# Mixture-of-experts item loop: emitting the first-item preparation only in the two widest row classes, with a floor on the class bounds

A Trainium2 kernel in raw Bass, reviewed for correctness before it was run.

## The reference

~~~python
import jax, jax.numpy as jnp
from jax import lax
import numpy as np
D_MODEL = 1024
BATCH = 1
SEQ = 1024
DEPTH = 1
MEM_LEN = 256
MLA_HEADS = 8
MLA_NOPE = 64
MLA_ROPE = 32
MLA_V = 64
MLA_Q_RANK = 256
MLA_KV_RANK = 128
FOX_HEADS = 8
FOX_HEAD_DIM = 64
MIX_WIDTH = MLA_HEADS * MLA_V + FOX_HEADS * FOX_HEAD_DIM
IN_COLS = MLA_Q_RANK + MLA_KV_RANK + MLA_ROPE + 3 * FOX_HEADS * FOX_HEAD_DIM + FOX_HEADS
X_HEADS = 4
X_HEAD_DIM = D_MODEL // X_HEADS
N_EXPERTS = 32
TOP_K = 4
D_EXPERT = D_MODEL
SWIGLU_LIMIT = 7.0
SWIGLU_ALPHA = 1.702
ROPE_THETA = 10000.0
Q_BLOCK = 128
EPS = 1e-6
kernel_name = "hymba_mla_fox_memxattn_moe"
def rmsnorm(x, g):
    xf = x.astype(jnp.float32)
    y = xf * lax.rsqrt(jnp.mean(xf * xf, axis=-1, keepdims=True) + EPS)
    return (y * g.astype(jnp.float32)).astype(x.dtype)
def rope(x, pos):
    half = x.shape[-1] // 2
    inv = ROPE_THETA ** (-jnp.arange(half, dtype=jnp.float32) / half)
    ang = pos.astype(jnp.float32)[:, None] * inv[None, :]
    cos = jnp.cos(ang).astype(x.dtype)
    sin = jnp.sin(ang).astype(x.dtype)
    x1, x2 = x[..., :half], x[..., half:]
    return jnp.concatenate([x1 * cos - x2 * sin, x2 * cos + x1 * sin], axis=-1)
def causal_block_attention(q, k, v, scale, log_decay=None):
    B, H, S, Dk = q.shape
    nb = S // Q_BLOCK
    q_blocks = q.reshape(B, H, nb, Q_BLOCK, Dk).transpose(2, 0, 1, 3, 4)
    key_pos = jnp.arange(S)
    if log_decay is None:
        xs = (jnp.arange(nb), q_blocks)
    else:
        c_blocks = log_decay.reshape(B, H, nb, Q_BLOCK).transpose(2, 0, 1, 3)
        xs = (jnp.arange(nb), q_blocks, c_blocks)
    def one_block(args):
        i, qi = args[0], args[1]
        s = jnp.einsum('bhqd,bhkd->bhqk', qi, k, preferred_element_type=jnp.float32) * scale
        if log_decay is not None:
            s = s + args[2][..., :, None] - log_decay.astype(jnp.float32)[:, :, None, :]
        q_pos = i * Q_BLOCK + jnp.arange(Q_BLOCK)
        mask = key_pos[None, :] <= q_pos[:, None]
        s = jnp.where(mask, s, jnp.finfo(jnp.float32).min)
        p = jax.nn.softmax(s, axis=-1)
        return jnp.einsum('bhqk,bhkd->bhqd', p.astype(v.dtype), v)
    out = lax.map(one_block, xs)
    return out.transpose(1, 2, 0, 3, 4).reshape(B, H, S, v.shape[-1])
def hybrid_mixer(hn, w_in, q_norm, w_q_up, kv_norm, w_kv_up, b_forget, g_out_mla, g_out_fox, w_o):
    B, S, _ = hn.shape
    proj = hn @ w_in
    fw = FOX_HEADS * FOX_HEAD_DIM
    cuts = list(np.cumsum([MLA_Q_RANK, MLA_KV_RANK, MLA_ROPE, fw, fw, fw]))
    q_lat, kv_lat, k_pe, fq, fk, fv, f_logit = jnp.split(proj, cuts, axis=-1)
    pos = jnp.arange(S)
    q = (rmsnorm(q_lat, q_norm) @ w_q_up).reshape(B, S, MLA_HEADS, MLA_NOPE + MLA_ROPE).transpose(0, 2, 1, 3)
    q_mla = jnp.concatenate([q[..., :MLA_NOPE], rope(q[..., MLA_NOPE:], pos)], axis=-1)
    kv = (rmsnorm(kv_lat, kv_norm) @ w_kv_up).reshape(B, S, MLA_HEADS, MLA_NOPE + MLA_V).transpose(0, 2, 1, 3)
    k_rope = rope(k_pe[:, None, :, :], pos)
    k_mla = jnp.concatenate([kv[..., :MLA_NOPE], jnp.broadcast_to(k_rope, (B, MLA_HEADS, S, MLA_ROPE))], axis=-1)
    v_mla = kv[..., MLA_NOPE:]
    o_mla = causal_block_attention(q_mla, k_mla, v_mla, (MLA_NOPE + MLA_ROPE) ** -0.5)
    heads = lambda t: t.reshape(B, S, FOX_HEADS, FOX_HEAD_DIM).transpose(0, 2, 1, 3)
    log_f = jax.nn.log_sigmoid(f_logit.astype(jnp.float32) + b_forget.astype(jnp.float32))
    c = jnp.cumsum(log_f, axis=1).transpose(0, 2, 1)
    o_fox = causal_block_attention(heads(fq), heads(fk), heads(fv), FOX_HEAD_DIM ** -0.5, c)
    o_mla = o_mla.transpose(0, 2, 1, 3).reshape(B, S, MLA_HEADS * MLA_V)
    o_fox = o_fox.transpose(0, 2, 1, 3).reshape(B, S, fw)
    o = jnp.concatenate([rmsnorm(o_mla, g_out_mla), rmsnorm(o_fox, g_out_fox)], axis=-1)
    return o @ w_o
def memory_cross_attention(hn, mem, mem_norm, w_xq, w_mem_kv, w_xo):
    B, S, _ = hn.shape
    M = mem.shape[1]
    mn = rmsnorm(mem, mem_norm)
    q = (hn @ w_xq).reshape(B, S, X_HEADS, X_HEAD_DIM)
    kv = (mn @ w_mem_kv).reshape(B, M, 2, X_HEADS, X_HEAD_DIM)
    k, v = kv[:, :, 0], kv[:, :, 1]
    s = jnp.einsum('bshd,bmhd->bhsm', q, k, preferred_element_type=jnp.float32) * X_HEAD_DIM ** -0.5
    p = jax.nn.softmax(s, axis=-1)
    o = jnp.einsum('bhsm,bmhd->bshd', p.astype(v.dtype), v).reshape(B, S, D_MODEL)
    return o @ w_xo
def moe_ffn(hn, w_router, b_router, w_gate_up, b_gate_up, w_down, b_down):
    B, S, D = hn.shape
    T = B * S
    xt = hn.reshape(T, D)
    logits = (xt @ w_router).astype(jnp.float32) + b_router.astype(jnp.float32)
    top_vals, top_idx = lax.top_k(logits, TOP_K)
    gates = jax.nn.softmax(top_vals, axis=-1)
    flat_e = top_idx.reshape(-1)
    order = jnp.argsort(flat_e)
    e_sorted = flat_e[order]
    tok = order // TOP_K
    group_sizes = jnp.bincount(flat_e, length=N_EXPERTS).astype(jnp.int32)
    xs = xt[tok]
    h = lax.ragged_dot(xs, w_gate_up, group_sizes) + b_gate_up[e_sorted]
    glu = jnp.minimum(h[:, ::2], SWIGLU_LIMIT)
    lin = jnp.clip(h[:, 1::2], -SWIGLU_LIMIT, SWIGLU_LIMIT)
    act = glu * jax.nn.sigmoid(SWIGLU_ALPHA * glu) * (lin + 1.0)
    y = lax.ragged_dot(act, w_down, group_sizes) + b_down[e_sorted]
    y = y * gates.reshape(-1)[order].astype(y.dtype)[:, None]
    out = jax.ops.segment_sum(y, tok, num_segments=T)
    return out.reshape(B, S, D)
def setup_inputs(seed: int = 0) -> dict:
    key = jax.random.key(seed)
    ks = jax.random.split(key, 32)
    f32 = jnp.float32
    L = DEPTH
    nrm = lambda k, shape, fan_in: jax.random.normal(k, shape, f32) * (fan_in ** -0.5)
    gain = lambda k, shape: 1.0 + 0.02 * jax.random.normal(k, shape, f32)
    small = lambda k, shape: 0.01 * jax.random.normal(k, shape, f32)
    return {
        "x": jax.random.normal(ks[0], (BATCH, SEQ, D_MODEL), f32),
        "mem": jax.random.normal(ks[1], (BATCH, MEM_LEN, D_MODEL), f32),
        "ln_mix": gain(ks[2], (L, D_MODEL)),
        "w_in": nrm(ks[3], (L, D_MODEL, IN_COLS), D_MODEL),
        "q_norm": gain(ks[4], (L, MLA_Q_RANK)),
        "w_q_up": nrm(ks[5], (L, MLA_Q_RANK, MLA_HEADS * (MLA_NOPE + MLA_ROPE)), MLA_Q_RANK),
        "kv_norm": gain(ks[6], (L, MLA_KV_RANK)),
        "w_kv_up": nrm(ks[7], (L, MLA_KV_RANK, MLA_HEADS * (MLA_NOPE + MLA_V)), MLA_KV_RANK),
        "b_forget": jax.random.uniform(ks[8], (L, FOX_HEADS), f32, minval=1.0, maxval=4.0),
        "g_out_mla": gain(ks[9], (L, MLA_HEADS * MLA_V)),
        "g_out_fox": gain(ks[10], (L, FOX_HEADS * FOX_HEAD_DIM)),
        "w_o": nrm(ks[11], (L, MIX_WIDTH, D_MODEL), MIX_WIDTH),
        "ln_cross": gain(ks[12], (L, D_MODEL)),
        "mem_norm": gain(ks[13], (L, D_MODEL)),
        "w_xq": nrm(ks[14], (L, D_MODEL, D_MODEL), D_MODEL),
        "w_mem_kv": nrm(ks[15], (L, D_MODEL, 2 * D_MODEL), D_MODEL),
        "w_xo": nrm(ks[16], (L, D_MODEL, D_MODEL), D_MODEL),
        "ln_ffn": gain(ks[17], (L, D_MODEL)),
        "w_router": nrm(ks[18], (L, D_MODEL, N_EXPERTS), D_MODEL),
        "b_router": small(ks[19], (L, N_EXPERTS)),
        "w_gate_up": nrm(ks[20], (L, N_EXPERTS, D_MODEL, 2 * D_EXPERT), D_MODEL),
        "b_gate_up": small(ks[21], (L, N_EXPERTS, 2 * D_EXPERT)),
        "w_down": nrm(ks[22], (L, N_EXPERTS, D_EXPERT, D_MODEL), D_EXPERT),
        "b_down": small(ks[23], (L, N_EXPERTS, D_MODEL)),
        "ln_final": gain(ks[24], (D_MODEL,)),
    }
def reference(x, mem, ln_mix, w_in, q_norm, w_q_up, kv_norm, w_kv_up, b_forget, g_out_mla, g_out_fox, w_o,
              ln_cross, mem_norm, w_xq, w_mem_kv, w_xo, ln_ffn, w_router, b_router, w_gate_up, b_gate_up,
              w_down, b_down, ln_final):
    h = x
    for l in range(DEPTH):
        h = h + hybrid_mixer(rmsnorm(h, ln_mix[l]), w_in[l], q_norm[l], w_q_up[l], kv_norm[l], w_kv_up[l],
                             b_forget[l], g_out_mla[l], g_out_fox[l], w_o[l])
        h = h + memory_cross_attention(rmsnorm(h, ln_cross[l]), mem, mem_norm[l], w_xq[l], w_mem_kv[l], w_xo[l])
        h = h + moe_ffn(rmsnorm(h, ln_ffn[l]), w_router[l], b_router[l], w_gate_up[l], b_gate_up[l],
                        w_down[l], b_down[l])
    return rmsnorm(h, ln_final)
_drawn_inputs = setup_inputs
def setup_inputs(seed=0):
    import zlib
    import numpy as np
    out = dict(_drawn_inputs(seed))
    spreads = {}
    factors = {'ln_cross': 5.987,
     'mem_norm': 4.406,
     'b_gate_up': 39.974,
     'b_down': 45.84,
     'ln_final': 8.115,
     'ln_ffn': 5.517,
     'b_router': 6.986}
    for name, (base, spread) in spreads.items():
        noise = np.random.default_rng([zlib.crc32(name.encode()), seed]).standard_normal(out[name].shape)
        drawn = base * np.exp(spread * noise) if base else spread * noise
        out[name] = __import__('jax').numpy.asarray(drawn.astype(out[name].dtype))
    for name, factor in factors.items():
        out[name] = (out[name] * factor).astype(out[name].dtype)
    return out
~~~

## The kernel before

This version passed the check below.

Parts that the change does not touch are left out, as marked.

~~~python
from contextlib import ExitStack
import concourse.bass as bass
import numpy as np
from concourse import mybir
F32 = mybir.dt.float32
BF16 = mybir.dt.bfloat16
I32 = mybir.dt.int32
U32 = mybir.dt.uint32
ALU = mybir.AluOpType
ACT = mybir.ActivationFunctionType
AX = mybir.AxisListType.X
P = 128
EPS = 1e-6
MASKED = -1e30
class Handoff:
    def __init__(self, sem, name):
        self.full = sem(name + "_full")
        self.free = sem(name + "_free")
        self.base = 0
    def after(self, fills):
        later = object.__new__(Handoff)
        later.full, later.free, later.base = self.full, self.free, self.base + fills
        return later
def shapes(x, mem, w_q_up, w_router, w_in):
# ... lines 25 to 41 left out
    S.ITEMS = S.E + S.MORE
    S.CLASSES = 6
    return S
def build(nc, S, a, out):
    T, D, NT, KD, H, FW, E, CAP = S.T, S.D, S.NT, S.KD, S.H, S.FW, S.E, S.CAP
    ctx = ExitStack()
    with ctx:
        def sem(name):
            return ctx.enter_context(nc.semaphore(name))
        base = (nc.sbuf_base + 63) // 64 * 64
        class Region:
            def __init__(self, start, end):
                self.at, self.end = base + int(start * 1024), base + int(end * 1024)
            def __call__(self, name, shape, dt=F32):
                t = nc.alloc_sbuf_tensor_at(name, shape, dt, offset=self.at)
                size = int(np.prod(shape[1:])) * (2 if dt == BF16 else 4)
                self.at += (size + 63) // 64 * 64
                assert self.at <= self.end, (name, (self.at - base) / 1024)
                return t
        keep = Region(0, 15)
# ... lines 62 to 80 left out
        BP = 3 * S.E
# ... lines 82 to 84 left out
        CN, XN, RN = 0, 16, 24
        spent_at = keep.at
        w_r_at = keep.at
        w_r = keep("w_r", [P, KD, E])
        ident_x, mask_x = (nc.alloc_sbuf_tensor_at(n, [P, P], BF16, offset=w_r_at + 2 * P * k)
                           for k, n in enumerate(("ident_x", "mask_x")))
        rn_t_at = keep.at
        rn_t = keep("rn_t", [P, KD, P])
        spent_end = keep.at
        lg = keep("lg", [P, NT, E])
        xscale = keep("xscale", [P, NT])
        cnt = keep("cnt", [P, E])
        bounds = keep("bounds", [P, S.CLASSES], I32)
        keep.at, keep_at = spent_at, keep.at
        more = keep("more", [P, 4, E])
        NQ = S.MORE + 2
        le = keep("le", [P, NQ, E])
        le2 = keep("le2", [P, NQ, E])
        assert keep.at <= spent_end
        keep.at = keep_at
        h_res = Region(15, 47)("h_res", [P, NT, D])
        km = Region(47, 55)("km", [P, KD, S.M])
# ... lines 107 to 135 left out
        rsum = r("rsum", [P, H])
        a_end = r.at
        assert S.RO == 32
        r = Region(95, 130)
# ... lines 140 to 148 left out
        HP = H // 2
# ... lines 150 to 155 left out
        prob_t = [[r(f"prob_t{s_}{a_}", [P, NT >> s_, P]) for a_ in range(2)] for s_ in range(2)]
        assert r.at <= a_end
        r.at = a_end
        low = r("low", [P, 4 * NT])
        rs = r("rs", [P, 4 * NT])
        rr = r("rr", [P, 4 * NT])
        r = Region(27, 28)
        assert r.at >= base + 15 * 1024 + 3 * NT * P * 4
        rr_row = [r(f"rr_row{y}", [2 * NT, P]) for y in range(2)]
        r = Region(159, 167)
        q_fox, k_fox = r("q_fox", [P, T]), r("k_fox", [P, T])
        r = Region(167, 175)
        v_now = [r(f"v_now{y}", [P, NT, P]) for y in range(2)]
        r = Region(31, 47)
        q_mla, k_mla = r("q_mla", [S.DQ, 2, T]), r("k_mla", [S.DQ, 2, T])
        r = Region(191, 207)
        cneg = [r("cneg0", [P, T]), nc.alloc_sbuf_tensor_at("cneg1", [P, T], F32, offset=rn_t_at)]
        rr_all = r("rr_all", [P, T])
        square = [r(f"square{y}", [P, T]) for y in range(2)]
        MIX = D // HP
        mix_w = [Region(119, 127)("mix_w", [P, KD, MIX]), Region(63, 71)("mix_w_last", [P, KD, MIX])]
        mix_out = [[r(f"mix_out{n}_{s}", [P, S.MT, MIX]) for s in range(2)]
                   for n, r in enumerate((Region(155, 159), Region(79, 83)))]
        W_O_FIRST = 6
        w_xq = Region(175, 207)("w_xq", [P, KD, D])
        row = Region(171, 175)("row", [P, D])
        vw = Region(63, 95)("vw", [P, KD, D])
        r = Region(143, 171)
        px = r("px", [P, S.XH, S.M])
        px_t = r("px_t", [P, KD, P])
        sq_c = r("sq_c", [P, D])
        st_x = r("st_x", [P, 32])
        assert r.at <= base + 163 * 1024
        r = Region(163, 171)
        hn_t = r("hn_t", [P, KD, P])
        sq_h = nc.alloc_sbuf_tensor_at("sq_h", [P, D], F32, offset=r.at)
        qx_t = r("qx_t", [P, KD, P])
        rn = Region(95, 127)("rn", [P, NT, D])
        r = Region(127, 143)
        sum_now = r("sum_now", [P, 1])
        rstd_now = r("rstd_now", [P, 1])
        lg_now = r("lg_now", [P, E])
        val8 = r("val8", [P, 8])
        idx8 = r("idx8", [P, 8], U32)
        idxf = r("idxf", [P, 8])
        eq = r("eq", [P, S.TOP, E])
        sel = r("sel", [P, NT, E])
        sel_b = r("sel_b", [P, NT, E], BF16)
        run_b = r("run_b", [P, NT, E], BF16)
        run_all = r("run_all", [P, P], BF16)
        part = r("part", [P, NT, E])
        part_sum = r("part_sum", [P, NT])
        size, order = r("size", [P, E]), r("order", [P, E])
        size_col, order_col, where_col = (r(n, [P, 1]) for n in ("size_col", "order_col", "where_col"))
        ahead_of = r("ahead_of", [P, E])
        at_place = r("at_place", [P, E], BF16)
        spread_b = r("spread_b", [P, 2, P], BF16)
        widths = r("widths", [P, S.CLASSES - 1])
        over_b = r("over_b", [P, S.CLASSES - 1], BF16)
        WIDTHS = [P, 144, 160, 184, 208, CAP]
        assert len(WIDTHS) == S.CLASSES
        SLOTS = 6
        slots = [Region(95 + 16 * c, 111 + 16 * c)(f"slot{c}", [P, KD, 512]) for c in range(SLOTS)]
        r = Region(63, 95)
        act_t = r("act_t", [P, KD, CAP])
        y_t = r("y_t", [P, KD, CAP])
        assert r.at == base + 79 * 1024
        y_sb = r("y_sb", [P, 2, D])
        xg = r("xg", [P, 2, D])
        r = Region(47, 63)
        xe_t = r("xe_t", [P, KD, CAP])
        hot = r("hot", [P, NT, CAP], BF16)
        r = Region(191, 207)
        b_gu = r("b_gu", [P, E * 2 * KD])
        b_dn = r("b_dn", [P, E * KD])
        glu = [r(f"glu{b}", [P, CAP]) for b in range(2)]
        lin = [r(f"lin{b}", [P, CAP]) for b in range(2)]
        sig = [r(f"sig{b}", [P, CAP]) for b in range(2)]
        ix = r("ix", [P, 2, 2])
        ixs = r("ixs", [P, 4])
        ixp = r("ixp", [P, 4])
        gidx = r("gidx", [P, 2], I32)
        sidx = r("sidx", [P, 4], I32)
        share = r("share", [P, 2])
        ov = r("ov", [P, 8, NQ])
        h_out = Region(15, 47)("h_out", [P, NT, D])
        last_rows = Region(59, 63)("last_rows", [P, D])
        g_fin = r("g_fin", [P, D])
        expert_b = r("expert_b", [BP, E], BF16)
        this_b = r("this_b", [BP, P], BF16)
        b_fp = nc.alloc_sbuf_tensor_at("b_fp", [BP, D], F32, offset=base + 71 * 1024)
        b_mid = nc.alloc_sbuf_tensor_at("b_mid", [BP, D], BF16, offset=base + 75 * 1024)
        b_thrice = nc.alloc_sbuf_tensor_at("b_thrice", [P, KD, BP], F32, offset=base + 75 * 1024)
        sum_f = r("sum_f", [P, NT])
        rstd_f = r("rstd_f", [P, NT])
        sum_l, rstd_l = r("sum_l", [P, 2]), r("rstd_l", [P, 2])
        def scratch(name, shape, dt=F32):
            return nc.dram_tensor(name, shape, dt, kind="Internal").ap()
        d_q = scratch("d_q", [H, S.DQ, T])
        d_k = scratch("d_k", [H, S.DQ, T])
        d_fq = scratch("d_fq", [FW, T])
        d_fk = scratch("d_fk", [FW, T])
        d_cneg = scratch("d_cneg", [H, T])
        d_rr = scratch("d_rr", [2, 2, T])
        d_vw = scratch("d_vw", [S.XH * S.M, D])
        d_xn = scratch("d_xn", [T, D])
        d_sum = scratch("d_sum", [T, D])
        d_gate = scratch("d_gate", [T * E, 1])
        bank = [ctx.enter_context(nc.psum_tensor(f"bank{b}", [P, 512], F32)) for b in range(4)]
        wide = [ctx.enter_context(nc.psum_tensor(f"wide{b}", [P, 1024], F32)) for b in range(2)]
        pt = bank[0:2]
        pp = bank[2:4]
        def bank_u(g):
            return wide[0][:, g * 512:(g + 1) * 512]
        bank_c = wide[1]
        pp2 = [wide[0][:, 0:512], wide[0][:, 512:1024]]
        SCALE = [float(S.DQ) ** -0.5, float(S.DN) ** -0.5]
        A_ST = [(1, 2, S.DQ), (0, 3, S.DQ), (0, 5, S.DQ), (1, 4, S.DQ), (1, 1, P), (0, 2, P)]
        A_PT = [5, 4]
        def a_in_use(b, i):
            return a_pt[b].base + (1 if isinstance(i, int) and i == 0 else A_PT[b] * i)
        def a_st_use(g, i, more):
            b, k, _ = A_ST[g]
            return a_pt[b].base + A_PT[b] * i + 1 + k - (1 if g in (2, 3) and not more else 0)
        NP = 2 * NT
        B_TILES = [6, 0, 7, 1, 5, 2, 4, 3]
        assert sorted(B_TILES) == list(range(NT))
        B_PAIRS = [(y, i) for y in range(2) for i in B_TILES]
        B_ROWS = (NT, NP - 1)
        B_MIX = [(NT + 2 * (n // S.MT), n // S.MT, n % S.MT) for n in range(S.XH * S.MT)]
        assert S.XH * S.MT * P == S.XH * S.M and B_MIX[-1][0] < NP - 1
        B_VALUES = [1 if p < NT - 1 and p % 2 or p == NP - 1 else 0 for p in range(NP)]
        B_PO = [B_VALUES.count(0), B_VALUES.count(1) + S.XH]
        def b_values_use(p):
            b = B_VALUES[p]
            return b, B_VALUES[:p + 1].count(b) + (S.XH if p == NP - 1 else 0)
        def b_mix_use(hd):
            return B_VALUES[:NT].count(1) + hd + 1
        def b_groups():
            used, at_, plan, rows_ = [0, 0], 0, [], []
            def take():
                nonlocal at_
                b = at_ % 2
                at_ += 1
                used[b] += 1
                return b, used[b]
            for p, (_, i) in enumerate(B_PAIRS):
                plan.append([[take() for _ in range(i // 4 + 1)] for _ in range(2)])
                if p in B_ROWS:
# ... lines 305 to 312 left out
        def b_loop(eng, body):
            with eng.Fori(0, HP - 1) as h:
                body(h, False)
            body(HP - 1, True)
        B_PLAN, B_PLAN_ROWS, B_PT = b_groups()
# ... lines 318 to 323 left out
        ENGINES = 5
# ... lines 325 to 380 left out
        C_ITEMS = [(t, y) for y in range(2) for t in range(3)] + [(t, y) for t in range(3, NT) for y in range(2)]
        C_SUMS, C_TURN = 3, 2 * NT - 2
# ... lines 383 to 417 left out
        def further_blocks(eng, body, at_first, at_last, some=None):
            some = any_further(eng) if some is None else some
            with eng.If(some > 0):
                at_first()
                with eng.Fori(E, S.ITEMS) as i:
                    active = eng.value_load(items[0:1, 2, bass.ds(i, 1)], min_val=0, max_val=1)
                    with eng.If(active > 0):
                        body(i)
                barrier(eng, 5)
# ... lines 427 to 430 left out
        BIAS_ROWS = 2
        r_ss, r_rstd, r_rnt, r_chosen, r_ex, r_rn = (
            sem("r_ss"), sem("r_rstd"), sem("r_rnt"), sem("r_chosen"), sem("r_ex"), sem("r_rn"))
        SELECTED, PLACED, LISTED = 1, 2, 3
# ... lines 435 to 448 left out
        F_TILES = [(0, 2), (2, 6), (6, 8)]
# ... lines 450 to 456 left out
        def _(sp):
# ... lines 458 to 487 left out
            def store_qk(i):
# ... lines 489 to 499 left out
                sp.dma_start(d_cneg[:, bass.ds(i * P, P)], cneg_sb[:, :]).then_inc(a_st[6].free, 16)
            with sp.Fori(0, NT - 1) as i:
                load_x(i + 1)
                store_qk(i)
# ... lines 504 to 547 left out
            def b_loads(h, last_mix):
# ... lines 549 to 556 left out
                if last_mix:
                    load(w_o[:, W_O_FIRST:, :], rows(a["w_o"][0])[:, W_O_FIRST:, :], ld["w_o"])
            with sp.Fori(0, HP - 2) as h:
                b_loads(h, False)
            b_loads(HP - 2, True)
# ... lines 562 to 612 left out
            def sp_item(i):
                refill(i, expert_of(i))
            with sp.Fori(1, E) as i:
                sp_item(i)
            def rows_for_norm():
# ... lines 618 to 633 left out
        def _(po):
# ... lines 635 to 669 left out
            a_pre(0)
            with po.Fori(0, NT - 1) as i:
                a_latent(i)
                a_pre(i + 1)
# ... lines 674 to 697 left out
            gain(0, W_O_FIRST)
            with po.Fori(0, HP - 1) as h:
                for y in range(2):
                    po.wait_ge(b_ot, NP * h + NT * (y + 1))
# ... lines 702 to 737 left out
            r_power(0)
            with po.Fori(2, NT - 2) as i:
                x_rows(i + 2)
                r_rows(i - 2)
# ... lines 742 to 795 left out
            po.wait_ge(s_st, 16 * (NT + 1))
            with po.Fori(1, E) as i:
                shares(i - 1)
                gather(i + 1)
# ... lines 800 to 837 left out
        def _(ac):
# ... lines 839 to 907 left out
            a_pre(0)
            with ac.Fori(0, NT - 1) as i:
                a_main(i, True)
            a_main(NT - 1, False)
            arrive(ac)
            def b_exp(h, p, a_, first=False):
                y, i = B_PAIRS[p]
                L = P * (i + 1)
# ... lines 916 to 1014 left out
            x_body(0, None)
            with ac.Fori(1, NT - 1) as i:
                x_body(i, i - 1)
            x_body(NT - 1, NT - 2, False)
# ... lines 1019 to 1087 left out
            step(0, expert_at(0), None, True)
            with ac.Fori(1, E - 1) as i:
                step(i, expert_at(i), i - 1)
            step(E - 1, expert_at(E - 1), E - 2, last=True)
# ... lines 1092 to 1101 left out
        def _(pe):
# ... lines 1103 to 1199 left out
            pe.wait_ge(ld["w_in"], 80)
            with pe.Fori(0, NT - 1) as i:
                a_tile(i, True)
            a_tile(NT - 1, False)
# ... lines 1204 to 1207 left out
            def scores(h, p, a_):
                i = B_PAIRS[p][1]
                L = P * (i + 1)
# ... lines 1211 to 1221 left out
            def scores_pair(h, p):
                i = B_PAIRS[p][1]
                L = P * (i + 1)
# ... lines 1225 to 1391 left out
            pe.wait_ge(ld["w_r"], 32)
            with pe.Fori(2, NT - 2) as i:
                x_body(i, i - 1, i - 2)
            x_body(NT - 2, NT - 3, NT - 4, 1)
# ... lines 1396 to 1399 left out
            x_logits(NT - 1)
            listed = wide[1][:, 512:]
            pe.wait_ge(r_chosen, SELECTED)
            product(listed[:, 0:E], [(ones_b[:, :], run_all[:, 0:E])])
            product(listed[:, E:E + 1], [(run_all[:, :], ones_b[:, 0:1])]).then_inc(r_rank, 1)
            for t in range(NT):
                m = product(pp[1][:, t * E:(t + 1) * E],
# ... lines 1407 to 1409 left out
            for k in range(2):
                product(listed[:, (2 + k) * E:(3 + k) * E], [(spread_b[:, k, :], at_place[:, :])])
            product(listed[:, 4 * E:4 * E + S.CLASSES - 1], [(ones_b[:, :], over_b[:, :])]).then_inc(r_rank, 1)
            def if_second(n, yes, no):
                if n is None:
                    return yes()
                with pe.If(n > P):
                    yes()
                with pe.Else():
                    no()
            def e_index(i, n=None):
# ... lines 1421 to 1426 left out
                if_second(n, lambda: tokens(1, NT).then_inc(e_pt[0].full, 1),
                          lambda: tokens(1, 1).then_inc(e_pt[0].full, 1))
            def e_turn_in(i, groups, n=None):
                pe.wait_ge(e_xg, 32 * (i + 1))
                for g in groups:
# ... lines 1432 to 1499 left out
                            x.then_inc(e_dn[k % (KD - 1)].full, 1)
                    if hd == 0:
                        pe.wait_ge(b_gain, BIAS_ROWS)
                    for c0, c1, s in (((0, 512, e_rows[0].full),),
                                      ((512, 768, e_dn[1].full), (768, 1024, e_rows[1].full)))[hd]:
                        pe.matmul(wide[1][:, c0:c1], this_b[:, :], b_rows[:, c0:c1], start=False, stop=c1 % 512 == 0)\
                            .then_inc(s, 1)
                    if hd == 0:
                        turn_in()
            def rows_in(i):
                return pe.value_load(items[0:1, 1, bass.ds(i, 1)], min_val=0, max_val=CAP)
            def whole(i, before, w, n_before, later, look_ahead=None):
                pe.wait_ge(e_xt, i + 1)
                e_gate_up(i, 0, 2, w)
                e_index(i + 1, later)
                if before is not None:
                    if_second(n_before, lambda: e_turn_out(before, (0, 1)), nothing)
                e_gate_up(i, 2, 3, w)
                if before is not None:
                    if_second(n_before, lambda: e_turn_out(before, (2, 3)), no_second_rows)
                e_gate_up(i, 3, 8, w)
                e_turn_in(i + 1, (0, 1), later)
                if w == P:
                    e_rows_down(i, lambda: e_turn_in(i + 1, (2, 3), later))
                    look_ahead()
                    return
                e_down_first(i, w)
                e_turn_in(i + 1, (2, 3), later)
                e_down(i, (1, 3, 4, 5), w)
                if look_ahead is not None:
                    look_ahead()
                e_down(i, (6, 7), w)
            pe.wait_ge(r_chosen, LISTED)
            held, held_before, held_later = (
                pe.alloc_register(n) for n in ("rows_held", "rows_before", "rows_later"))
            pe.reg_mov(held_before, 0)
            pe.reg_mov(held, rows_in(0))
            pe.reg_mov(held_later, rows_in(1))
            below = []
            for c in range(S.CLASSES - 1):
                if c == 3:
                    e_index(0)
                below.append(pe.value_load(bounds[0:1, c:c + 1], min_val=0, max_val=E))
            below.append(E)
            pe.wait_ge(r_ex, 3)
            for b in range(2):
                pe.wait_ge(e_rows[b].free, e_rows[b].base + 1)
                for m in range(4 * b, 4 * b + 4):
                    x = pe.transpose(wide[1][0:BP, m * P:(m + 1) * P],
                                     b_thrice[:, m, :], ident)
                x.then_inc(e_rows[b].full, 1)
            at = pe.alloc_register("item_at")
            pe.reg_mov(at, 0)
            LEVELS = 5
            assert E <= 2 ** LEVELS
            def item(w):
                i, n, n_before = pe.snap(at), pe.snap(held), pe.snap(held_before)
                later = pe.snap(held_later)
                def look_ahead():
                    pe.reg_mov(held_before, n)
                    pe.reg_mov(held, later)
                    pe.reg_mov(held_later, rows_in(i + 2))
                with pe.If_lt(at, 1):
                    e_turn_in(0, range(4))
                whole(i, i - 1, w, n_before, later, look_ahead)
                pe.reg_mov(at, i + 1)
            def up_to(end, w, level):
                with pe.Fori(0, 2):
                    with pe.If_lt(at, end):
                        if level == 1:
                            item(w)
                        else:
                            up_to(end, w, level - 1)
            for c, w in enumerate(reversed(WIDTHS)):
                up_to(below[c], w, LEVELS)
            assert S.T * S.TOP <= E * P
            def pe_further(i):
                whole(i, None, CAP, None, None)
                e_turn_out(i, beyond=True)
            further_blocks(pe, pe_further, nothing, nothing)
        @block.vector
        def _(ve):
            def scaled(dst, src, g, k, w):
                return ve.tensor_tensor(dst, src.rearrange("p (k t) -> p k t", k=k),
                                        g.unsqueeze(2).to_broadcast([P, k, w]), ALU.mult)
            for hd in (*m_pt, *m_pp):
                ve.sem_inc(hd.free, 1)
            ve.wait_ge(ld["small"], 32)
            n = 0
            for t in range(S.MT):
                for g in range(KD // 4):
                    b = n % 2
                    ve.wait_ge(m_pt[b].full, n // 2 + 1)
                    scaled(mem_t[:, 4 * g:4 * g + 4, t * P:(t + 1) * P], pt[b][:, :], g_mem[:, 4 * g:4 * g + 4], 4, P)\
                        .then_inc(m_pt[b].free, 1)
                    ve.drain().then_inc(m_ss, 1)
                    n += 1
            n = 0
            for g in range(KD // 2):
                b = n % 2
                ve.wait_ge(m_pp[b].full, n // 2 + 1)
                ve.tensor_copy(km[:, 2 * g:2 * g + 2, :].rearrange("p k t -> p (k t)"), pp[b][:, :])\
                    .then_inc(m_pp[b].free, 1)
                n += 1
            for g in range(KD // 2):
                b = n % 2
                ve.wait_ge(m_pp[b].full, n // 2 + 1)
                ve.tensor_copy(vm_t[:, 2 * g:2 * g + 2, :].rearrange("p k t -> p (k t)"), pp[b][:, :])\
                    .then_inc(m_pp[b].free, 1)
                n += 1
            barrier(ve, 1)
            ve.wait_ge(ld["swapped"], 96)
            ve.memset(rsum[:, :], 0.0)
            def x_copies_a(i):
                for g in range(2):
                    ve.wait_ge(a_pt[g].full, a_in_use(g, i))
                    scaled(xt[:, 4 * g:4 * g + 4, :], pt[g][:, :], g_mix[:, 4 * g:4 * g + 4], 4, P)\
                        .then_inc(a_pt[g].free, 1)
                ve.drain().then_inc(a_xt, 1)
                ve.sem_inc(a_x.free, 1)
            def a_tile(i, more):
                ve.wait_ge(a_rstd, i + 1)
                ve.wait_ge(a_pp[0].full, a_pp[0].base + 2 * i + 1)
                ve.tensor_scalar(lat[:, :], pp[0][:, 0:S.LAT], rstd_a[:, bass.ds(i, 1)], None, ALU.mult)\
                    .then_inc(a_pp[0].free, 1)
                ve.drain()
                ve.tensor_tensor(fz[:, 0, :], lat[:, S.LAT - H:S.LAT], bf_row[:, :], ALU.add)
                ve.drain()
                ve.tensor_scalar(fz[:, 4, :], fz[:, 0, :], -1.0, None, ALU.mult)
                ve.drain()
# ... lines 1630 to 1672 left out
            ve.wait_ge(ld["rope"], 32)
            with ve.Fori(0, NT - 1) as i:
                a_tile(i, True)
            a_tile(NT - 1, False)
            arrive(ve)
            def row_low(h, p, a_):
                y, i = B_PAIRS[p]
                L = P * (i + 1)
# ... lines 1681 to 1786 left out
                ve.wait_ge(x_w[0].full, x_w_use(0, "L", i))
                ve.wait_ge(r_rstd, i + 1)
                apart(ve)
                ve.scalar_tensor_tensor(out=lg_now[:, :], in0=wide[1][:, 0:E], scalar=rstd[:, bass.ds(RN + i, 1)],
                                        in1=br_row[:, :], op0=ALU.mult, op1=ALU.add).then_inc(x_w[0].free, 1)
            def r_select(i):
                def tile(v, j):
                    return v[:, bass.ds(j, 1), :].rearrange("p o e -> p (o e)")
                ve.drain()
                ve.max(val8[:, :], lg_now[:, :])
                ve.drain()
                ve.max_index(idx8[:, :], val8[:, :], lg_now[:, :])
                ve.tensor_scalar(tile(lg, i), lg_now[:, :], val8[:, 0:1], None, ALU.subtract)
                ve.drain()
                ve.tensor_copy(idxf[:, :], idx8[:, :])
                ve.drain()
                ve.tensor_tensor(eq[:, :, :], iota[:, 0:E].unsqueeze(1).to_broadcast([P, S.TOP, E]),
                                 idxf[:, 0:S.TOP].unsqueeze(2).to_broadcast([P, S.TOP, E]), ALU.is_equal)
                ve.drain()
                ve.tensor_reduce(tile(sel, i), eq[:, :, :].rearrange("p j e -> p e j"), AX, ALU.add)
                ve.drain()
                ve.tensor_copy(tile(sel_b, i), tile(sel, i))
                upto = run_all[:, 0:E] if isinstance(i, int) and i == NT - 1 else tile(run_b, i + 1)
                ve.tensor_tensor(upto, tile(run_b, i), tile(sel, i), ALU.add)
                ve.drain()
            def x_body(i, before, done, more=True):
                ve.wait_ge(x_s.full, i + 1)
                ve.tensor_reduce(st_x[:, 4:4 + S.XH], wide[0][:, :].rearrange("p (h m) -> p h m", h=S.XH), AX, ALU.max)
                ve.drain()
                ve.tensor_scalar(st_x[:, 8:8 + S.XH], st_x[:, 4:4 + S.XH], xscale[:, bass.ds(i, 1)], -1.0,
                                 ALU.mult, ALU.mult)\
                    .then_inc(x_nm, 1)
                ve.wait_ge(x_p, i + 1)
                ve.reciprocal(st_x[:, 16:16 + S.XH], st_x[:, 12:12 + S.XH])
                ve.drain()
                ve.tensor_tensor(px[:, :, :], px[:, :, :],
                                 st_x[:, 16:16 + S.XH].unsqueeze(2).to_broadcast([P, S.XH, S.M]), ALU.mult)\
                    .then_inc(x_pn, 1)
                if more:
                    x_copies_in(i + 2)
                if done is not None:
                    r_copies(done)
                if before is not None:
                    x_residual(before)
                for g in range(2):
                    ve.wait_ge(x_pt[g].full, x_pt_use(g, "P", i))
                    ve.tensor_copy(px_t[:, 4 * g:4 * g + 4, :].rearrange("p k t -> p (k t)"), pt[g][:, :])\
                        .then_inc(x_pt[g].free, 1)
                ve.drain().then_inc(x_pxt, 1)
                if done is not None:
                    r_logits(done)
                    r_select(done)
            ve.memset(run_b[:, 0, :], 0.0)
            ve.memset(run_all[:, :], 0.0)
            ve.tensor_copy(spread_b[:, 0, :], pcol.to_broadcast([P, P]))
            ve.memset(shift[:, 0:E], 1.0)
            ve.memset(items[:, 2, 0:E], 1)
            for c in range(S.CLASSES - 1):
                ve.memset(widths[:, c:c + 1], float(WIDTHS[S.CLASSES - 2 - c]))
            ve.wait_ge(c_rstd, 2)
            x_copies_in(1)
            x_body(0, None, None)
            x_body(1, 0, None)
            with ve.Fori(2, NT - 2) as i:
                x_body(i, i - 1, i - 2)
            x_body(NT - 2, NT - 3, NT - 4, False)
            x_body(NT - 1, NT - 2, NT - 3, False)
            r_copies(NT - 2)
            x_residual(NT - 1)
            r_logits(NT - 2)
            r_copies(NT - 1)
            r_select(NT - 2)
            r_logits(NT - 1)
            r_select(NT - 1)
            ve.sem_inc(r_chosen, 1)
            listed = wide[1][:, 512:]
            ve.wait_ge(r_rank, 1)
            ve.tensor_scalar(size_col[:, :], listed[:, E:E + 1], float(CAP), None, ALU.min)
            ve.tensor_scalar(size[:, :], listed[:, 0:E], float(CAP), None, ALU.min)
            ve.tensor_copy(cnt[:, :], listed[:, 0:E])
            ve.drain()
            ve.scalar_tensor_tensor(out=order_col[:, :], in0=size_col[:, :], scalar=-float(E), in1=pcol,
                                    op0=ALU.mult, op1=ALU.add)
            ve.scalar_tensor_tensor(out=order[:, :], in0=size[:, :], scalar=-float(E), in1=iota[:, 0:E],
                                    op0=ALU.mult, op1=ALU.add)
            ve.drain()
            ve.tensor_scalar(ahead_of[:, :], order[:, :], order_col[:, :], None, ALU.is_lt)
            ve.tensor_copy(spread_b[:, 1, :], size_col[:, :].to_broadcast([P, P]))
            ve.tensor_scalar(over_b[:, :], widths[:, :], size_col[:, :], None, ALU.is_lt)
            ve.drain()
            ve.tensor_reduce(where_col[:, :], ahead_of[:, :], AX, ALU.add)
            ve.drain()
            ve.tensor_scalar(at_place[:, :], iota[:, 0:E], where_col[:, :], None, ALU.is_equal)
            ve.drain().then_inc(r_chosen, 1)
            ve.wait_ge(r_rank, 2)
            ve.scalar_tensor_tensor(out=key[:, :, :].rearrange("p t e -> p (t e)"), in0=pp[1][:, 0:NT * E], scalar=1.0,
                                    in1=sel[:, :, :].rearrange("p t e -> p (t e)"), op0=ALU.add, op1=ALU.mult)
            ve.wait_ge(r_rank, 3)
            ve.tensor_copy(items[:, 0:2, 0:E], listed[:, 2 * E:4 * E].rearrange("p (k e) -> p k e", k=2))
            ve.tensor_copy(bounds[:, 0:S.CLASSES - 1], listed[:, 4 * E:4 * E + S.CLASSES - 1])
            ve.drain().then_inc(r_chosen, 1)
            def expert_at(i):
                return ve.value_load(items[0:1, 0, bass.ds(i, 1)], min_val=0, max_val=E - 1)
            def one_hot(i, e, t):
                return ve.tensor_scalar(hot[:, t, :], iota, shift[:, bass.ds(i, 1)],
                                        key[:, t, bass.ds(e, 1)], ALU.add, ALU.is_equal)
            def indices(i, e):
                ve.wait_ge(e_pt[0].full, index_use(i))
                ve.tensor_copy(ix[:, :, :], pt[0][:, 0:4].rearrange("p (h c) -> p h c", h=2)).then_inc(e_pt[0].free, 1)
                ve.drain()
                ids = dict(in0=ix[:, :, 0], scalar=float(8 * T), in1=ix[:, :, 1], op0=ALU.add, op1=ALU.add)
                ve.scalar_tensor_tensor(out=gidx[:, :], **ids).then_inc(e_idx, 1)
                ve.scalar_tensor_tensor(out=ixs[:, 0:2], **ids)
                ve.drain()
                ve.scalar_tensor_tensor(out=ixs[:, 2:4], in0=ixs[:, 0:2], scalar=float(E),
                                        in1=iota[:, bass.ds(e, 1)].to_broadcast([P, 2]), op0=ALU.mult, op1=ALU.add)
                ve.drain()
            def x_copies(i, groups=range(4)):
                for g in groups:
                    b, k = g % 2, g // 2 + 1
                    ve.wait_ge(e_pt[b].full, turn_in_use(b, i, k))
                    scaled(xe_t[:, 2 * g:2 * g + 2, :], pt[b][:, :], g_ffn[:, 2 * g:2 * g + 2], 2, CAP)\
                        .then_inc(e_pt[b].free, 1)
                if groups[-1] == 3:
                    ve.drain().then_inc(e_xt, 1)
            def hots(i, e):
                for t in range(NT):
                    one_hot(i, e, t)
                ve.drain().then_inc(e_hot, 1)
            first = expert_at(0)
            hots(0, first)
            indices(0, first)
            ve.tensor_copy(ixp[:, :], ixs[:, :])
            ve.wait_ge(r_ex, 2)
            ve.tensor_tensor(part[:, :, :], part[:, :, :], sel[:, :, :], ALU.mult)
            ve.drain()
            ve.tensor_reduce(part_sum[:, :], part[:, :, :], AX, ALU.add)
            ve.drain()
            ve.reciprocal(part_sum[:, :], part_sum[:, :])
            ve.drain()
            ve.tensor_tensor(part[:, :, :], part[:, :, :], part_sum[:, :].unsqueeze(2).to_broadcast([P, NT, E]), ALU.mult)
            ve.drain().then_inc(r_gate, 1)
            x_copies(0)
            hots(1, expert_at(1))
            def step(i, e, last=False):
                follow, nxt = expert_at(i + 1), None if last else expert_at(i + 2)
                for m in range(KD):
                    b = m % 2
                    ve.wait_ge(e_gu[b].full, e_gu[b].base + 4 * i + m // 2 + 1)
                    ve.tensor_scalar(glu[b][:, :], pp[b][:, 0:CAP], b_gu[:, bass.ds(e * 2 * KD + 2 * m, 1)], 7.0,
                                     ALU.add, ALU.min).then_inc(e_glu, 1)
                    ve.tensor_scalar(lin[b][:, :], pp[b][:, CAP:2 * CAP], b_gu[:, bass.ds(e * 2 * KD + 2 * m + 1, 1)],
                                     7.0, ALU.add, ALU.min).then_inc(e_gu[b].free, 1)
                    if m % 2 == 1:
                        ve.sem_inc(e_w[m // 2].free, 1)
                    ve.drain()
                    ve.tensor_scalar(lin[b][:, :], lin[b][:, :], -7.0, 1.0, ALU.max, ALU.add)
                    ve.drain()
                    ve.tensor_tensor(lin[b][:, :], lin[b][:, :], glu[b][:, :], ALU.mult)
# ... lines 1946 to 1972 left out
            def items_beyond():
# ... lines 1974 to 2005 left out
                ve.drain()
                ve.tensor_scalar(ov[:, 4, :], ov[:, 4, :], 0.0, float(CAP), ALU.max, ALU.min)
                ve.tensor_copy(items[:, 0, E:E + NQ], ov[:, 5, :])
                ve.tensor_copy(items[:, 2, E:E + NQ], ov[:, 2, :])
# ... lines 2010 to 2017 left out
            items_beyond()
            with ve.Fori(1, E - 1) as i:
                ve_item(i)
            step(E - 1, expert_at(E - 1), True)
# ... lines 2022 to 2060 left out
def kernel(**inputs):
# ... lines 2062 to 2066 left out
    S = shapes(v["x"], v["mem"], v["w_q_up"], v["w_router"], v["w_in"])
    C = _np.ascontiguousarray
    def chunks(g):
        return g.reshape(-1, P).T
    at = _np.arange(P)
    const = [_np.eye(P), at[:, None] <= at[None, :], _np.where(at[:, None] < at[None, :], MASKED, 0.0),
             _np.tile(_np.arange(S.CAP), (P, 1)), at[:, None]]
# ... lines 2074 to 2079 left out
    E, KD, D = S.E, S.KD, S.D
# ... lines 2081 to 2096 left out
    a = {n: nc.dram_tensor(f"in_{n}", w.shape, _mybir.dt.from_np(w.dtype), kind="ExternalInput").ap()
         for n, w in feed.items()}
    out = nc.dram_tensor("out_h", v["x"].shape, F32, kind="ExternalOutput").ap()
# ... lines 2100 to 2103 left out
~~~

## The change

The tensor engine's item program is emitted once per row-width class, and each copy carried a branch that turns in the first item's tokens. The change keeps that branch only in the classes of width CAP and 208, making the other four copies shorter and sparing their items a comparison. To ensure the first item always runs in one of those two classes, the Vector engine raises the bound of class 1 to at least one by taking a maximum with a small constant row, `at_least`. A first item with fewer rows then runs at width 208, which only computes some unused columns.

~~~diff
--- before.py
+++ after.py
@@ -213,8 +213,9 @@
         widths = r("widths", [P, S.CLASSES - 1])
         over_b = r("over_b", [P, S.CLASSES - 1], BF16)
         WIDTHS = [P, 144, 160, 184, 208, CAP]
         assert len(WIDTHS) == S.CLASSES
+        FIRST_CLASS = 1
         SLOTS = 6
         slots = [Region(95 + 16 * c, 111 + 16 * c)(f"slot{c}", [P, KD, 512]) for c in range(SLOTS)]
         r = Region(63, 95)
         act_t = r("act_t", [P, KD, CAP])
@@ -245,8 +246,9 @@
         this_b = r("this_b", [BP, P], BF16)
         b_fp = nc.alloc_sbuf_tensor_at("b_fp", [BP, D], F32, offset=base + 71 * 1024)
         b_mid = nc.alloc_sbuf_tensor_at("b_mid", [BP, D], BF16, offset=base + 75 * 1024)
         b_thrice = nc.alloc_sbuf_tensor_at("b_thrice", [P, KD, BP], F32, offset=base + 75 * 1024)
+        at_least = r("at_least", [P, S.CLASSES - 1])
         sum_f = r("sum_f", [P, NT])
         rstd_f = r("rstd_f", [P, NT])
         sum_l, rstd_l = r("sum_l", [P, 2]), r("rstd_l", [P, 2])
         def scratch(name, shape, dt=F32):
@@ -1551,28 +1553,29 @@
             at = pe.alloc_register("item_at")
             pe.reg_mov(at, 0)
             LEVELS = 5
             assert E <= 2 ** LEVELS
-            def item(w):
+            def item(w, may_be_first):
                 i, n, n_before = pe.snap(at), pe.snap(held), pe.snap(held_before)
                 later = pe.snap(held_later)
                 def look_ahead():
                     pe.reg_mov(held_before, n)
                     pe.reg_mov(held, later)
                     pe.reg_mov(held_later, rows_in(i + 2))
-                with pe.If_lt(at, 1):
-                    e_turn_in(0, range(4))
+                if may_be_first:
+                    with pe.If_lt(at, 1):
+                        e_turn_in(0, range(4))
                 whole(i, i - 1, w, n_before, later, look_ahead)
                 pe.reg_mov(at, i + 1)
-            def up_to(end, w, level):
+            def up_to(end, w, level, may_be_first):
                 with pe.Fori(0, 2):
                     with pe.If_lt(at, end):
                         if level == 1:
-                            item(w)
+                            item(w, may_be_first)
                         else:
-                            up_to(end, w, level - 1)
+                            up_to(end, w, level - 1, may_be_first)
             for c, w in enumerate(reversed(WIDTHS)):
-                up_to(below[c], w, LEVELS)
+                up_to(below[c], w, LEVELS, c <= FIRST_CLASS)
             assert S.T * S.TOP <= E * P
             def pe_further(i):
                 whole(i, None, CAP, None, None)
                 e_turn_out(i, beyond=True)
@@ -1838,8 +1841,10 @@
                     r_select(done)
             ve.memset(run_b[:, 0, :], 0.0)
             ve.memset(run_all[:, :], 0.0)
             ve.tensor_copy(spread_b[:, 0, :], pcol.to_broadcast([P, P]))
+            ve.memset(at_least[:, :], 0.0)
+            ve.memset(at_least[:, FIRST_CLASS:FIRST_CLASS + 1], 1.0)
             ve.memset(shift[:, 0:E], 1.0)
             ve.memset(items[:, 2, 0:E], 1)
             for c in range(S.CLASSES - 1):
                 ve.memset(widths[:, c:c + 1], float(WIDTHS[S.CLASSES - 2 - c]))
@@ -1882,9 +1887,9 @@
             ve.scalar_tensor_tensor(out=key[:, :, :].rearrange("p t e -> p (t e)"), in0=pp[1][:, 0:NT * E], scalar=1.0,
                                     in1=sel[:, :, :].rearrange("p t e -> p (t e)"), op0=ALU.add, op1=ALU.mult)
             ve.wait_ge(r_rank, 3)
             ve.tensor_copy(items[:, 0:2, 0:E], listed[:, 2 * E:4 * E].rearrange("p (k e) -> p k e", k=2))
-            ve.tensor_copy(bounds[:, 0:S.CLASSES - 1], listed[:, 4 * E:4 * E + S.CLASSES - 1])
+            ve.tensor_tensor(bounds[:, 0:S.CLASSES - 1], listed[:, 4 * E:4 * E + S.CLASSES - 1], at_least[:, :], ALU.max)
             ve.drain().then_inc(r_chosen, 1)
             def expert_at(i):
                 return ve.value_load(items[0:1, 0, bass.ds(i, 1)], min_val=0, max_val=E - 1)
             def one_hot(i, e, t):
~~~

## The check

The check is the build for the chip, then a run in the instruction-level simulator with its race detector on. The run must end, and the outputs must be finite and agree with the reference within bounds. The ways it can end:

A. it passes
B. a data race: two accesses to the same memory (SBUF, PSUM or DRAM) that nothing orders, a PSUM bank conflict among them
C. a semaphore race: a wait that different increments can meet, or an increment or clear that is not ordered with a wait and can change what the wait sees
D. deadlock or hang: instructions wait on each other for ever, whether the build finds the cycle, the simulator stops, or the run times out
E. NaN or inf turns up in an output or on the way
F. wrong values: finite, but they differ from the reference by more than the check allows
G. a read of memory that was never written or still holds another tile's data, or an access out of bounds
H. the build refuses the kernel: no space, an operand or instruction that the hardware rules do not allow, or a check of the builder such as low-precision accumulation
I. the chip stops the program with an error

## The review, before the run

**Class logic.** `widths` column c holds `WIDTHS[4 - c]`: 208, 184, 160, 144, 128. So `below[0]` counts experts above 208 rows (run at CAP) and `below[1]` counts those above 184 (run at 208). With `at_least = [0, 1, 0, 0, 0]`, item 0 runs at c = 0 or c = 1, which is what `c <= FIRST_CLASS` emits. After that `at` is 1, and a later bound of 0 fails `If_lt(at, end)`. Five nested two-trip loops still cover E = 32. Safe.

**Running item 0 wider than needed.** `whole` picks `e_rows_down` only for `w == P`, while `if_second` decides on rows `n > P`. These disagree only if item 0 has at most 128 rows. Items are ordered by size and 4096 choices fall on 32 experts, so the maximum exceeds 128 unless every expert has exactly 128. The Vector engine reads `pp[b][:, 0:CAP]` whatever the width. Safe for drawn inputs.

**Semaphores.** `e_turn_in(0, range(4))` still executes exactly once, so `e_pt` and `e_xt` counts do not move. `bounds` is still published by `ve.drain().then_inc(r_chosen, 1)` before PE loads it.

**The new instruction.** `ve.tensor_tensor(bounds..., listed[...], at_least[:, :], ALU.max)` has one PSUM input and one SBUF input, equal shapes, and whole-number results into I32. Many drains lie between the memsets and this read. Legal.

**Where `at_least` lives.** The last rebinding of `r` before the allocation is `r = Region(191, 207)`; `h_out` and `last_rows` use their own regions. Counting from 191 KiB:
- `b_gu` takes 2 KiB and `b_dn` 1 KiB; `glu`, `lin` and `sig` take 6 KiB. That reaches 200 KiB.
- Six small tensors take 384 bytes. `ov` takes at most 576 bytes, since the `spent_end` assert holds NQ to 18.
- `g_fin` takes 4 KiB, `expert_b` 64 bytes and `this_b` 256 bytes.

So `at_least` starts near 205 KiB and space remains. The same bytes belong to `w_xq = Region(175, 207)("w_xq", [P, KD, D])`, which fills all 32 KiB. Chunk k = 7 of `w_xq` spans 203–207 KiB, so `at_least` covers five of its columns on all 128 partitions.

**When it is written.** The two memsets stand with those of `run_b`, `shift` and `widths`, before `ve.wait_ge(c_rstd, 2)`, `x_copies_in(1)` and `x_body(0, None, None)`. Cross-attention is only starting there. `w_xq` must be resident to form `qx_t` for each tile, and `x_body` still feeds tiles through `x_copies_in(i + 2)`. The neighbouring memsets are harmless because `run_b` and `widths` sit in `Region(127, 143)`, while `shift` and `items` predate the change. The other tensors shown of this last binding of 191–207 belong to the expert phase, after `w_xq` is finished.

**What orders the accesses.** The writers of those bytes are the DMA that loads `w_xq` and now the Vector memsets; the reader is PE. Bytes 191–207 hold `cneg`, `rr_all` and `square` in the attention phase, so the load can only come after it, close to the memsets. No shown Vector wait before the memsets names that load, and its completion semaphore would order it, as the Trainium skill's page "DMA: Bandwidth & Descriptors" explains. Waiting for the load would not suffice either: PE reads chunk 7 for tile after tile, and the memsets signal nothing to PE. `x_copies_in(0)` must already have gone out earlier, since only tile 1 follows the memsets, so PE need not wait for them.

If the memset lands last, five query columns use weights of 0 or 1. If the DMA lands last, `at_least` holds weights, the floor is lost, and item 0 could miss its turn-in. The race detector should object before either result appears.

Least trusted: `at_least = r("at_least", [P, S.CLASSES - 1])` together with its early memsets. The load's wait and PE's cross-attention body are in omitted lines.

A 5%, B 83%, C 1%, D 2%, E 1%, F 6%, G 1%, H 1%, I 0%.

Forecast: B

## The result

The version failed with a data race.

~~~text
RaceCondition: Single-core race (core 0)
WRITE(at_least_219) without proper synchronization with prior op WRITE(w_xq_150) that updates ld_w_xq to 32, but this WRITE only waited on ld_w_xq >= 16. The prior op is SDMA packets on HWDGE queue of SP (qSPDynamicHW) engines 0,1,2,3,4,5,6,7,8,9,10,11,12,13,14,15 (#168 on engine 0).
Prior Instruction I-503 :  SP DMACopy wait:S[c_sum]>=1 out=[dt.float32@w_xq_150_set:[[8192, 128], [1024, 8], [1, 1024]]] in=[dt.float32@in_w_xq_set:[[1024, 128], [131072, 8], [1, 1024]]] queue=qSPDynamicHW mode=Copy oob_is_err=True cce_op=AluOpType.bypass single_packet=False ant_dge_precooked=True  update:S[ld_w_xq]+=16
Current Instruction I-10023 : DVE Memset out=[dt.float32@at_least_219_set:[[5, 128], [1, 5]]] mode=Const constant=0 
  F
~~~

## The repair

A later version passed the same check. Against the failing version:

~~~diff
--- before.py
+++ after.py
@@ -204,19 +204,19 @@
         run_b = r("run_b", [P, NT, E], BF16)
         run_all = r("run_all", [P, P], BF16)
         part = r("part", [P, NT, E])
         part_sum = r("part_sum", [P, NT])
         size, order = r("size", [P, E]), r("order", [P, E])
         size_col, order_col, where_col = (r(n, [P, 1]) for n in ("size_col", "order_col", "where_col"))
         ahead_of = r("ahead_of", [P, E])
         at_place = r("at_place", [P, E], BF16)
         spread_b = r("spread_b", [P, 2, P], BF16)
-        widths = r("widths", [P, S.CLASSES - 1])
+        widths, at_least = (r(n, [P, S.CLASSES - 1]) for n in ("widths", "at_least"))
         over_b = r("over_b", [P, S.CLASSES - 1], BF16)
         WIDTHS = [P, 144, 160, 184, 208, CAP]
         assert len(WIDTHS) == S.CLASSES
         FIRST_CLASS = 1
         SLOTS = 6
         slots = [Region(95 + 16 * c, 111 + 16 * c)(f"slot{c}", [P, KD, 512]) for c in range(SLOTS)]
         r = Region(63, 95)
         act_t = r("act_t", [P, KD, CAP])
         y_t = r("y_t", [P, KD, CAP])
@@ -241,19 +241,18 @@
         ov = r("ov", [P, 8, NQ])
         h_out = Region(15, 47)("h_out", [P, NT, D])
         last_rows = Region(59, 63)("last_rows", [P, D])
         g_fin = r("g_fin", [P, D])
         expert_b = r("expert_b", [BP, E], BF16)
         this_b = r("this_b", [BP, P], BF16)
         b_fp = nc.alloc_sbuf_tensor_at("b_fp", [BP, D], F32, offset=base + 71 * 1024)
         b_mid = nc.alloc_sbuf_tensor_at("b_mid", [BP, D], BF16, offset=base + 75 * 1024)
         b_thrice = nc.alloc_sbuf_tensor_at("b_thrice", [P, KD, BP], F32, offset=base + 75 * 1024)
-        at_least = r("at_least", [P, S.CLASSES - 1])
         sum_f = r("sum_f", [P, NT])
         rstd_f = r("rstd_f", [P, NT])
         sum_l, rstd_l = r("sum_l", [P, 2]), r("rstd_l", [P, 2])
         def scratch(name, shape, dt=F32):
             return nc.dram_tensor(name, shape, dt, kind="Internal").ap()
         d_q = scratch("d_q", [H, S.DQ, T])
         d_k = scratch("d_k", [H, S.DQ, T])
         d_fq = scratch("d_fq", [FW, T])
         d_fk = scratch("d_fk", [FW, T])
@@ -1836,20 +1835,20 @@
                     ve.tensor_copy(px_t[:, 4 * g:4 * g + 4, :].rearrange("p k t -> p (k t)"), pt[g][:, :])\
                         .then_inc(x_pt[g].free, 1)
                 ve.drain().then_inc(x_pxt, 1)
                 if done is not None:
                     r_logits(done)
                     r_select(done)
             ve.memset(run_b[:, 0, :], 0.0)
             ve.memset(run_all[:, :], 0.0)
             ve.tensor_copy(spread_b[:, 0, :], pcol.to_broadcast([P, P]))
-            ve.memset(at_least[:, :], 0.0)
-            ve.memset(at_least[:, FIRST_CLASS:FIRST_CLASS + 1], 1.0)
+            for c in range(S.CLASSES - 1):
+                ve.memset(at_least[:, c:c + 1], 1.0 if c == FIRST_CLASS else 0.0)
             ve.memset(shift[:, 0:E], 1.0)
             ve.memset(items[:, 2, 0:E], 1)
             for c in range(S.CLASSES - 1):
                 ve.memset(widths[:, c:c + 1], float(WIDTHS[S.CLASSES - 2 - c]))
             ve.wait_ge(c_rstd, 2)
             x_copies_in(1)
             x_body(0, None, None)
             x_body(1, 0, None)
             with ve.Fori(2, NT - 2) as i:
~~~

## Which parts matter

Each of these was run through the same check:

- only the part of the repair at lines 213 to 213 (from `widths = r("widths", [P, S.CLASSES - 1])`) of the failing version: failed with a data race, as before
- only the part of the repair at lines 1845 to 1846 (from `ve.memset(at_least[:, :], 0.0)`) of the failing version: failed with a data race, as before
- the repair without its part at lines 250 to 250 (from `at_least = r("at_least", [P, S.CLASSES - 1])`) of the failing version: failed with a data race, as before
- the repair without its part at lines 1845 to 1846 (from `ve.memset(at_least[:, :], 0.0)`) of the failing version: failed with a data race, as before

## Why

Two separate faults lie in the new `at_least` lines. The runs show that both must go.

**First fault: the place.** `at_least = r("at_least", [P, S.CLASSES - 1])` takes its bytes from the last binding `r = Region(191, 207)`.
- `CAP` is 256, because `act_t` and `y_t` together must fill the 16 KiB up to `base + 79 * 1024`.
- From 191 KiB, `b_gu`, `b_dn` and the six `glu`, `lin` and `sig` tensors take 9 KiB. The six small tensors from `ix` to `share` take 384 bytes and `ov` at most 576 bytes.
- `g_fin` takes 4 KiB, `expert_b` 64 bytes and `this_b` 256 bytes.
- `at_least` therefore starts at no more than 205.25 KiB.

`w_xq = Region(175, 207)("w_xq", [P, KD, D])` fills 175 to 207 KiB, so `at_least` is five words inside its chunk k = 7 on every partition.

The earlier tensors of that binding whose uses are printed serve the expert phase. `at_least` is written much sooner, by memsets that stand before `ve.wait_ge(c_rstd, 2)` and the cross-attention bodies.

**How the message comes about.** The SP copy I-503 waits on `S[c_sum]>=1`, writes all of `w_xq` and raises `ld_w_xq` to 32. The Vector memset I-10023 writes `[[5, 128], [1, 5]]` with `constant=0`, so it is `ve.memset(at_least[:, :], 0.0)`. What the Vector engine had waited for covers `ld_w_xq` only to 16. Nothing puts the copy's data before or after the memset.

**Second fault: the two memsets.** `ve.memset(at_least[:, FIRST_CLASS:FIRST_CLASS + 1], 1.0)` writes a column that the memset just before it also writes, with no `ve.drain()` between them. The printed message names one race and does not name this pair.

**What each part of the repair does.**
- Line 213 puts `at_least` beside `widths` in `Region(127, 143)`, outside `w_xq`. Alone it fails: line 250 still rebinds the Python name to the old place, and the overlapping memsets remain.
- Dropping line 250 removes that rebinding. The repair without this part fails with a data race. These two parts are one change.
- The loop that memsets one column at a time writes each word once. Alone it fails, since the place is still wrong. The repair without it also fails with a data race, although `at_least` is then outside `w_xq`. That variant and the passing version cover the same bytes from the same point in the Vector program and differ only in that two overlapping writes became five disjoint ones, so the overlap is what decides.

All three parts are needed: the runs show it for two of them, and with line 250 dropped and line 213 unchanged the name `at_least` would have no allocation. The move is a cure: the bytes are no longer shared with `w_xq`. The new region is reused as well, since `slots[2]` covers 127 to 143 KiB. The last read of `at_least` comes earlier in Vector order than the last uses of `part`, which lies in the same region, and the full repair passed. The loop is also a real change, since it leaves no pair of writes to order.

The class logic, the floor on `bounds` and the `may_be_first` condition are untouched by the repair, and they passed with it.

**Not settled.** The messages of the four partial runs are not printed. Which load accounts for the first 16 of `ld_w_xq` is not shown. Keeping the two memsets with a `ve.drain()` between them, in the new place, was not run.

## On a chip

The clash with `w_xq` can do harm: depending on which write lands last, either five words per partition of the query weights become 0 or 1, or `at_least` holds weights and the floor on the bound is lost. This rests on the printed layout and on the Trainium skill's page "DMA: Bandwidth & Descriptors", by which data is known to have landed only at the full semaphore count. Whether two overlapping Vector memsets in a row can land in the wrong order on a chip is supported by nothing shown.

## The review in hindsight

The forecast was right, and the deciding step was the address count that ended in "`at_least` covers five of its columns on all 128 partitions". Setting the early memsets against the load of `w_xq` then named both parties of the tool's message.

There is one real gap. The review checked the memsets against their later reader ("Many drains lie between the memsets and this read") and against `w_xq`, but never against each other. It took the pair as one correct initialisation.

The slice `at_least[:, FIRST_CLASS:FIRST_CLASS + 1]` lies inside `at_least[:, :]`, and no `ve.drain()` stands between the two lines. In the parts shown, this kernel puts a drain between dependent Vector instructions, and the `widths` loop just below writes disjoint columns. That comparison would have pointed to the second race, which the run of the repair without its memset part supports. Moving the tensor alone would not have been enough.

## What to carry to other kernels

When a small tensor is added to a hand-placed region, compare the time of its first write with the phase in which the region's other tensors live, and list every allocation that covers the same bytes. A free address inside one region's bounds says nothing about another region that overlaps it. Then check the new writes against each other: here, filling a tensor and patching one column without a drain between them failed under the race detector even on one engine, while disjoint columns passed. After finding one race, go on looking, because the message here named one race and left another unnamed.
